# A change to a kernel

A Trainium2 kernel in Tile for eight cores. Each change is traced through the code before it is run; then its result is given, and at the end why.

## The inputs

From the reference program:

~~~python
D_MODEL = 1024
BATCH = 1
SEQ = 2048
DEPTH = 2
GRID_W = 64
CTX_LEN = 256
BRANCH_W = D_MODEL // 4
D_MIX = 4 * BRANCH_W
MLA_V_DIM = 64
MLA_HEADS = BRANCH_W // MLA_V_DIM
MLA_NOPE_DIM = 64
MLA_ROPE_DIM = 32
MLA_QK_DIM = MLA_NOPE_DIM + MLA_ROPE_DIM
MLA_Q_RANK = 192
MLA_KV_RANK = 128
GQA_HEAD_DIM = 64
GQA_HEADS = BRANCH_W // GQA_HEAD_DIM
GQA_KV_HEADS = GQA_HEADS // 2
CHUNK = 128
CM_GROUPS = 4
CM_GDIM = BRANCH_W // CM_GROUPS
FNET_GROUPS = 4
Q_BLOCK = 128
ROPE_THETA = 10000.0
EPS = 1e-6
IN_SPLITS = (
    MLA_Q_RANK, MLA_KV_RANK, MLA_ROPE_DIM, BRANCH_W,
    GQA_HEADS * GQA_HEAD_DIM, GQA_KV_HEADS * GQA_HEAD_DIM, GQA_KV_HEADS * GQA_HEAD_DIM, BRANCH_W,
    BRANCH_W, BRANCH_W, BRANCH_W,
    BRANCH_W, BRANCH_W,
)
IN_WIDTH = sum(IN_SPLITS)
SPLIT_IDX = tuple(sum(IN_SPLITS[: i + 1]) for i in range(len(IN_SPLITS) - 1))
kernel_name = "hybrid_parallel_groups_mla_gqa_gmlp_fnet_dit"
_drawn_inputs = setup_float32
def setup_float32(seed: int = 0) -> dict:
    key = jax.random.key(0)
    ks = jax.random.split(key, 24)
    f32 = jnp.float32
    def nrm(k, shape, scale):
        return jax.random.normal(k, shape, f32) * scale
    def gain(k, shape):
        return 1.0 + 0.02 * jax.random.normal(k, shape, f32)
    L, D = DEPTH, D_MODEL
    return {
        "x": nrm(ks[0], (BATCH, SEQ, D), 1.0),
        "c": nrm(ks[1], (BATCH, D), 1.0),
        "ctx": nrm(ks[2], (BATCH, CTX_LEN, D), 1.0),
        "c_ctx": nrm(ks[3], (D,), 1.0),
        "norm_g": gain(ks[4], (L, D)),
        "w_mod": nrm(ks[5], (L, D, 3 * D), 0.5 * D ** -0.5),
        "b_mod": nrm(ks[6], (L, 3 * D), 0.02),
        "w_in": nrm(ks[7], (L, D, IN_WIDTH), D ** -0.5),
        "mla_q_norm": gain(ks[8], (L, MLA_Q_RANK)),
        "mla_w_uq": nrm(ks[9], (L, MLA_Q_RANK, MLA_HEADS * MLA_QK_DIM), MLA_Q_RANK ** -0.5),
        "mla_kv_norm": gain(ks[10], (L, MLA_KV_RANK)),
        "mla_w_ukv": nrm(ks[11], (L, MLA_KV_RANK, MLA_HEADS * (MLA_NOPE_DIM + MLA_V_DIM)), MLA_KV_RANK ** -0.5),
        "mla_qn": gain(ks[12], (L, MLA_QK_DIM)),
        "mla_kn": gain(ks[13], (L, MLA_QK_DIM)),
        "gqa_qn": gain(ks[14], (L, GQA_HEAD_DIM)),
        "gqa_kn": gain(ks[15], (L, GQA_HEAD_DIM)),
        "cm_ln_g": gain(ks[16], (L, BRANCH_W)),
        "cm_ln_b": nrm(ks[17], (L, BRANCH_W), 0.02),
        "cm_w_s": nrm(ks[18], (L, CM_GROUPS, CHUNK, CHUNK), CHUNK ** -0.5),
        "cm_b_s": gain(ks[19], (L, CM_GROUPS, CHUNK)),
        "fnet_w": nrm(ks[20], (L, BRANCH_W, BRANCH_W), BRANCH_W ** -0.5),
        "w_out": nrm(ks[21], (L, D_MIX, D), D_MIX ** -0.5),
    }
def setup_float32(seed=0):
    import zlib
    import numpy as np
    out = dict(_drawn_inputs(seed))
    spreads = {}
    factors = {'ctx': 8.0,
     'c_ctx': 8.0,
     'norm_g': 7.781,
     'b_mod': 2.866,
     'mla_q_norm': 21.376,
     'mla_w_uq': 5.269,
     'mla_kv_norm': 24.051,
     'mla_qn': 8.0,
     'mla_kn': 8.0,
     'gqa_qn': 8.0,
     'gqa_kn': 8.0,
     'cm_ln_g': 8.0,
     'cm_ln_b': 8.0,
     'cm_b_s': 8.0}
    for name, (base, spread) in spreads.items():
        noise = np.random.default_rng([zlib.crc32(name.encode()), seed]).standard_normal(out[name].shape)
        drawn = base * np.exp(spread * noise) if base else spread * noise
        out[name] = __import__('jax').numpy.asarray(drawn.astype(out[name].dtype))
    for name, factor in factors.items():
        out[name] = (out[name] * factor).astype(out[name].dtype)
    return out
def setup_inputs():
    return {k: jnp.asarray(v).astype(jnp.bfloat16) for k, v in setup_float32(0).items()}
~~~

## The kernel

This version passes the check below. Parts that the changes do not touch are left out, as marked.

~~~python
import contextlib
import numpy as np
import ml_dtypes
import concourse.bass as bass
from concourse import mybir
from concourse.libnrt import PhysicalAddress
from concourse.replica_groups import get_dma_mask_from_physical, logical_to_physical_core_id
BF = mybir.dt.bfloat16
F32 = mybir.dt.float32
HF = mybir.dt.float16
ALU = mybir.AluOpType
ACTF = mybir.ActivationFunctionType
# ... lines 13 to 17 left out
VW = 646
# ... lines 19 to 34 left out
def _consts():
    off, parts = {}, []
    pos = 0
    def add(name, a):
# ... lines 39 to 43 left out
        parts.append(b)
    add("ident", np.eye(128))
# ... lines 46 to 109 left out
def kernel(tc, ins, outs):
    nc = tc.nc
    ins = {k: v[tuple(slice(None) for _ in v.shape)] for k, v in ins.items()}
# ... lines 113 to 130 left out
    ):
# ... lines 132 to 135 left out
        ring = {"m": 0, "free": [0, 1, 2]}
        banks = {}
        def A(shape=(128, 512), dt=F32, hold=False):
            i = ring["free"].pop(0)
            t = ps.tile(list(shape), dt, name="psa", offset=2048 * i)
            if hold:
                banks[id(t)] = i
            else:
                ring["free"].append(i)
            return t
        def rel(t):
            ring["free"].append(banks.pop(id(t)))
# ... lines 148 to 153 left out
        def after(ins_, prev, sync=True):
# ... lines 155 to 199 left out
        def load_w(l, names, W):
            ds_ = []
            for nm in names:
# ... lines 203 to 206 left out
                ds_.append(d_)
            return ds_
        def load_w4(l, W, part):
# ... lines 210 to 212 left out
            for a, b in (((512, 768),), ((0, 512), (768, 1024)))[part]:
                out.append(dma(out=W["w4"][:, :, a:b], in_=ins["w_in"][l, :, 1120 + a : 1120 + b].rearrange("(k p) c -> p k c", p=128)))
# ... lines 215 to 233 left out
        W0, mix = {}, {}
        def C(nm, n, p=128, p_lo=0):
            return cb[p_lo:p, off[nm] : off[nm] + n]
        ident = C("ident", 128)
        ones = C("ones", 128)
        nc.scalar.preload_act_table_set("natural_log_exp_and_others")
        cps = A((128, 1024), BF)
        nc.tensor.transpose(out=cps[:, 0:16], in_=vc0[:, :], identity=C("ident", 16, 16))
# ... lines 242 to 257 left out
        def mod_vec(l):
            mp = A()
# ... lines 260 to 265 left out
        def amod(l):
            for cnd in range(2):
                nc.vector.scalar_tensor_tensor(
                    out=Amod[:, l, cnd, :], in0=modc[l][:, 8:16, cnd], scalar=1.0, in1=vcg[:, 8 * l : 8 * l + 8], op0=ALU.add, op1=ALU.mult
# ... lines 270 to 272 left out
        def mod_rows():
            tp = A()
            nc.tensor.transpose(out=tp[0:6, 0:128], in_=mods[:, 0, :], identity=idf[:])
# ... lines 276 to 281 left out
        def mod_cols():
            tp = A()
            for R in range(8):
                nc.tensor.transpose(out=tp[:, 6 * R : 6 * R + 6], in_=mrows[:, R, :], identity=idf[0:6, 0:6])
# ... lines 286 to 293 left out
        tabm = cst.tile([96, 2, NT], F32, name="tabms")
        dma(out=tabm[:], in_=tm_d[bass.ds(pid, 1), :, :].rearrange("o p (a t) -> (o p) a t", a=2))
        xT = cst.tile([128, 8, NT], F32, name="xT")
        for k2 in range(4):
            tpx = A((128, 2, 512), BF)
            for kk in range(2):
                k = 2 * k2 + kk
                for h in range(2):
                    nc.tensor.transpose(out=tpx[:, kk, h * 128 : h * 128 + 128], in_=xin[:, h, k * 128 : k * 128 + 128], identity=ident)
                nc.tensor.transpose(out=tpx[:, kk, 256:288], in_=cin[:, k * 128 : k * 128 + 128], identity=C("ident", 32, 32))
            if k2 % 2:
                nc.scalar.copy(xT[:, 2 * k2 : 2 * k2 + 2, :], tpx[:, :, 0:NT])
            else:
                nc.vector.tensor_copy(xT[:, 2 * k2 : 2 * k2 + 2, :], tpx[:, :, 0:NT])
        norm = {"ss": PV()}
        banks[id(norm["ss"])] = 7
        for k2 in range(4):
            sq = st.tile([128, 2, NT], BF, name="sq0", tag="sq0", bufs=4)
            xk2 = xT[:, 2 * k2 : 2 * k2 + 2, :]
            if k2 % 2:
                nc.vector.tensor_mul(sq[:], xk2, xk2)
            else:
                nc.scalar.activation(sq[:], xk2, ACTF.Square)
            for kk in range(2):
                nc.tensor.matmul(norm["ss"][:, 0:NT], lhsT=ones, rhs=sq[:, kk, :], start=k2 + kk == 0, stop=k2 + kk == 4)
        cps = A((128, 1024), BF)
        nc.tensor.transpose(out=cps[:, 0:16], in_=vrg[:, :], identity=C("ident", 16, 16))
        nc.vector.tensor_copy(vcg[:], cps[:, 0:16])
        mod_cols()
        amod(0)
        cps = A((128, 1024), BF)
        nc.tensor.transpose(out=cps[:, 0:64], in_=vr[:, :], identity=C("ident", 64, 64))
        nc.vector.tensor_copy(vc_[:], cps[:, 0:64])
        dma(out=wm[:, 1], in_=ins["w_mod"][1].rearrange("(k p) c -> p k c", p=128))
        Kall = cst.tile([128, 8, 6, NT], HF, name="Kall", tag="Kall")
        Call = nc.dram_tensor("Call", [32, 8, VW + 256], BF, kind="Internal")
        load_w(0, ["w2"], W0)
        load_w4(0, W0, 0)
        dma(out=Kall[96:128].rearrange("p r h t -> p (r h t)"), in_=ki_d[:])
        lng = cst.tile([128, 2, 256], BF, name="lng")
        dma(out=lng[:], in_=ins["cm_ln_g"].partition_broadcast(128))
        lnb = cst.tile([128, 2, 256], BF, name="lnb")
        dma(out=lnb[:], in_=ins["cm_ln_b"].partition_broadcast(128))
        p0 = (pid % 4) * 32
        cbz = cst.tile([128, 4, 128], BF, name="cbz")
        nc.gpsimd.memset(cbz[:], 0.0)
        dma(out=cbz[0:2], in_=ins["cm_b_s"].rearrange("l (j g) p -> g (l j) p", g=2))
        cbc = cst.tile([128, 2, 2, 32], BF, name="cbcz")
        nc.gpsimd.memset(cbc[:], 0.0)
        for g in range(2):
            dma(out=cbc[g : g + 1, :, g, :], in_=ins["cm_b_s"][0:1, :, bass.ds(p0, 32)].rearrange("o (j g) p -> o j g p", g=2)[:, :, g, :])
        vnz = cst.tile([128, 2, 4, 128], BF, name="vnz")
        nc.gpsimd.memset(vnz[:], 0.0)
        load_w(0, ["w3", "w5"], W0)
        dfc = cst.tile([128, 2, 64], BF, name="dfcs")
        dma(out=dfc[:], in_=dfc_d[bass.ds(pid, 1), :, :].rearrange("o p (a t) -> (o p) a t", a=2))
        st_es.close()
        wk = es.enter_context(tc.sbuf_pool(name="wk", bufs=2, reuse_waits="tile"))
        cws = wk.tile([128, 8, 128], BF, name="cws", tag="t10", bufs=1)
        dma(out=cws[:], in_=ins["cm_w_s"].rearrange("l g p q -> p (l g) q"))
        cwc = wk.tile([32, 4, 128], BF, name="cwc", tag="att", bufs=1)
        dma(out=cwc[:], in_=ins["cm_w_s"][0, :, bass.ds(p0, 32), :].rearrange("g p q -> p g q"))
        hot_np = np.zeros((8, 128, 2), np.float32)
        for r in range(8):
            hot_np[r, :, r // 4] = 1
# ... lines 359 to 380 stand in the diff
            nc.scalar.activation(sq[:], xT[:, k, :], ACTF.Square)
            norm["sq", k] = sq
        def sumsq_mm(k):
            if k == 0:
                norm["ss"] = A(hold=True)
            nc.tensor.matmul(norm["ss"][:, 0:NT], lhsT=ones, rhs=norm.pop(("sq", k))[:], start=k == 0, stop=k == 7)
        def layer(l, W):
            last = l == 1
            NQ = 256 if last else NT
            def gcol(i, n=128, lo=0):
                return vc_[lo:n, i : i + 1]
            sm = 96.0 ** -0.5
            sg = 64.0 ** -0.5
            gq = cst.tile([128, 2], F32, name=f"gq{l}", tag="gq")
            nc.vector.tensor_scalar_mul(gq[:, 0:1], gcol(38 + l), sm)
            nc.vector.tensor_scalar_mul(gq[:, 1:2], gcol(42 + l), sg)
            rx = wk.tile([128, NT], F32, name="rx", tag="rx", bufs=1)
            nc.scalar.activation(rx[:], norm["ss"][:, 0:NT], ACTF.Ln, bias=EPS, scale=1.0 / 1024)
            nc.scalar.activation(rx[:], rx[:], ACTF.Exp, scale=-0.5)
            rel(norm["ss"])
            ring["free"] = [0, 1, 2]
            hx = wk.tile([128, 8, NT], HF, name="hx", tag="hx", bufs=1)
            def proj(dst, w, c0, M, n=NT):
                for k in range(8):
                    nc.tensor.matmul(dst, lhsT=w[:, k, c0 : c0 + M], rhs=hx[:, k, 0:n], start=k == 0, stop=k == 7)
            pA = A()
            pBC = MM()
            for k in range(8):
                tx = wk.tile([128, NT], F32, name="tx", tag="tx", bufs=3)
                nc.vector.tensor_mul(tx[:], xT[:, k, :], rx[:])
                Ax, sx = Amod[:, l, 0, k : k + 1], modc[l][:, k, 0:1]
                Ac, sc_ = Amod[:, l, 1, k : k + 1], modc[l][:, k, 1:2]
                nc.scalar.activation(hx[:, k, 0:256], tx[:, 0:256], ACTF.Identity, bias=sx, scale=Ax)
                nc.vector.tensor_scalar(hx[:, k, 256:288], tx[:, 256:288], Ac, sc_, op0=ALU.mult, op1=ALU.add)
                for dst, w, c0, M in ((pBC[:, 0:NT], "w0", 128, 128), (pBC[0:96, 512 : 512 + NT], "w0", 256, 96), (pA[:, 0:NT], "w0", 0, 128)):
                    nc.tensor.matmul(dst, lhsT=W[w][:, k, c0 : c0 + M], rhs=hx[:, k, :], start=k == 0, stop=k == 7)
            def hn_s(P, m, n, gain, tabx, s):
                g = dict(P=P, m=m, n=n)
                g["tab"] = tab = wk.tile([P, 2, m, NT], HF, name="tab", tag="pt", bufs=3)
                g["sq"] = wk.tile([P, m, NT], BF, name="sqh", tag="sq", bufs=2)
                nc.scalar.activation(g["sq"][:, :, 0:n], s, ACTF.Square)
                for i in range(2):
                    nc.vector.scalar_tensor_tensor(out=tab[:, i, :, 0:n], in0=s, scalar=gain, in1=tabx[:, i, 0:n].unsqueeze(1).broadcast_to([P, m, n]), op0=ALU.mult, op1=ALU.mult)
                return g
            def hn_n(g):
                P, m, n = g["P"], g["m"], g["n"]
                g["rs"] = wk.tile([P, m, NT], F32, name="rs_", tag="rs_", bufs=2)
                for j in range(m):
                    p = A()
                    nc.tensor.matmul(p[:, 0:n], lhsT=C("ones", 128, P) if P == 96 else C("oblk", 128), rhs=g["sq"][:, j, 0:n], start=True, stop=True)
                    nc.scalar.activation(g["rs"][:, j, 0:n], p[0:P, 0:n], ACTF.Ln, bias=EPS, scale=1.0 / (96 if P == 96 else 64))
                nc.scalar.activation(g["rs"][:, :, 0:n], g["rs"][:, :, 0:n], ACTF.Exp, scale=-0.5)
            def hn_r(g, out):
                P, m, n, tab = g["P"], g["m"], g["n"], g["tab"]
                rot = MM()[0:P, :].rearrange("p (m t) -> p m t", m=2)
                for j in range(m):
                    nc.tensor.matmul(rot[:, j, 0:n], lhsT=C("ident", P, P), rhs=tab[:, 0, j, 0:n], start=True, stop=False)
                    nc.tensor.matmul(rot[:, j, 0:n], lhsT=C("rtm", 96, 96) if P == 96 else C("rtg", 128), rhs=tab[:, 1, j, 0:n], start=False, stop=True)
                out(rot[:, 0:m, 0:n], g["rs"][:, :, 0:n])
            sqkv = wk.tile([128, NT], BF, name="sqkv", tag="sqs")
            nc.scalar.activation(sqkv[64:128], pBC[64:128, 0:NT], ACTF.Square)
            nc.scalar.activation(sqkv[0:64], pBC[0:64, 512 : 512 + NT], ACTF.Square)
            pk2 = MM()
            def k2_half(a):
                for k in range(a, a + 4):
# ... lines 446 to 451 left out
            sskv = A()
# ... lines 453 to 458 left out
            nc.vector.scalar_tensor_tensor(out=ckvn[64:128], in0=pBC[64:128, 0:NT], scalar=gcol(32 + l, 128, 64), in1=rkv[64:128], op0=ALU.mult, op1=ALU.mult)
            nc.vector.scalar_tensor_tensor(out=ckvn[0:64], in0=pBC[0:64, 512 : 512 + NT], scalar=gcol(32 + l, 64), in1=rkv[0:64], op0=ALU.mult, op1=ALU.mult)
            gk2 = hn_s(128, 1, NT, gcol(44 + l), tabg, pk2[:].rearrange("p (m t) -> p m t", m=2)[:, 0:1, 0:NT])
            sqcq = wk.tile([128, 2, NT], BF, name="sqcq", tag="sqcq", bufs=1)
            nc.scalar.copy(cqs[:, 0, 0:NQ], pA[:, 0:NQ])
            def tok_f(ti):
                t0, tn = ((0, 128), (128, 128), (256, 32))[ti]
                pf = A()
# ... lines 467 to 469 left out
                return nc.scalar.copy(dst, pf[0:tn, 0:256])
            v1w = W["ukv"][:].rearrange("p (h c) -> p h c", h=4)[:, :, 64:128]
            def tok_v(ti):
                t0, tn = ((0, 128), (128, 128), (256, 32))[ti]
                p = A()
# ... lines 475 to 478 left out
                return nc.scalar.copy(dst.rearrange("p (h c) -> p h c", c=65)[:, :, 0:64], p[0:tn, 0:384].rearrange("p (h c) -> p h c", c=64))
            mv = wk.tile([128, 3, 2], F32, name="mv", tag="mv", bufs=1)
            rs = wk.tile([128, 3], F32, name="rs", tag="rs", bufs=1)
            def tok_vn(ti):
                t0, tn = ((0, 128), (128, 128), (256, 32))[ti]
                p = A()
# ... lines 485 to 492 left out
                nc.vector.tensor_scalar(z[0:tn, :], p[0:tn, 0:256], mv[0:tn, ti, 0:1], rs[0:tn, ti : ti + 1], op0=ALU.subtract, op1=ALU.mult)
# ... lines 494 to 500 left out
            def k1_s(h0):
                p = MM()
                for j in range(2):
                    h = h0 + j
                    nc.tensor.matmul(p[0:64, j * 512 : j * 512 + NT], lhsT=W["ukv"][:, h * 128 : h * 128 + 64], rhs=ckvn[:], start=True, stop=True)
                    nc.tensor.matmul(p[64:96, j * 512 : j * 512 + NT], lhsT=cb[64:96, off["ident"] + 64 : off["ident"] + 96], rhs=kr[64:96, :], start=True, stop=True)
# ... lines 507 to 531 left out
            def u_step(j):
                p = A(hold=True)
                for k0 in (0, 4):
                    for k in range(k0, k0 + 4):
                        nc.tensor.matmul(p[:, 0:NQ], lhsT=W["w4"][:, k, 256 + 128 * j : 384 + 128 * j], rhs=hx[:, k, 0:NQ], start=k == 0, stop=k == 7)
                    yield
                nc.scalar.copy(uT[:, j, 0:NQ], p[:, 0:NQ])
                rel(p)
            M12 = wk.tile([128, 2, 2, 256], BF, name="M12", tag="t11", bufs=1)
            def m12_step(i):
                p = A(hold=True)
                nc.tensor.matmul(p[:, 0:256], lhsT=C("cc", 128), rhs=W["fw"][:, i, :], start=True, stop=True)
                nc.tensor.matmul(p[:, 256:512], lhsT=C("sc", 128), rhs=W["fw"][:, i, :], start=True, stop=True)
                yield
                nc.scalar.copy(M12[:, i, :, :], p[:].rearrange("p (a c) -> p a c", a=2))
                rel(p)
            def cq_norm():
                sscq = A()
                nc.tensor.matmul(sscq[:, 0:NQ], lhsT=ones, rhs=sqcq[:, 0, 0:NQ], start=True, stop=False)
                nc.tensor.matmul(sscq[:, 0:NQ], lhsT=C("ones", 128, 64), rhs=sqcq[0:64, 1, 0:NQ], start=False, stop=True)
# ... lines 552 to 555 left out
                nc.vector.scalar_tensor_tensor(out=cqn[:, 0, 0:NQ], in0=cqs[:, 0, 0:NQ], scalar=gcol(34 + l), in1=rcq[:, 0:NQ], op0=ALU.mult, op1=ALU.mult)
                nc.vector.scalar_tensor_tensor(out=cqn[0:64, 1, 0:NQ], in0=cqs[0:64, 1, 0:NQ], scalar=gcol(36 + l, 64), in1=rcq[0:64, 0:NQ], op0=ALU.mult, op1=ALU.mult)
# ... lines 558 to 560 left out
            def gate(i):
                wn, c0 = (("w3", 0), ("w4", 0), ("w4", 768), ("w5", 0))[i // 2]
                p = A(hold=True)
                for k0 in (0, 4):
                    for k in range(k0, k0 + 4):
                        nc.tensor.matmul(p[:, 0:NQ], lhsT=W[wn][:, k, c0 + 128 * (i % 2) : c0 + 128 * (i % 2) + 128], rhs=hx[:, k, 0:NQ], start=k == 0, stop=k == 7)
                    yield
                nc.scalar.copy(G[:, i, 0:NQ], p[:, 0:NQ])
                rel(p)
            def gates_act(a):
                nc.scalar.activation(yT[:, a : a + 2, 0:NQ], G[:, a : a + 2, 0:NQ], ACTF.Tanh, scale=0.5)
                nc.gpsimd.tensor_scalar(yT[:, a : a + 2, 0:NQ], yT[:, a : a + 2, 0:NQ], 1.0, 1.0, op0=ALU.add, op1=ALU.mult)
# ... lines 573 to 581 left out
            tok_v(2)
            hn_r(gk2, out_k2)
            nc.scalar.activation(sqcq[:, 0, 0:NQ], cqs[:, 0, 0:NQ], ACTF.Square)
            nc.scalar.activation(sqcq[0:64, 1, 0:NQ], cqs[0:64, 1, 0:NQ], ACTF.Square)
            hn_n(gkb)
            hn_r(gka, out_k1(0))
            hn_r(gkb, out_k1(2))
            cqn = cq_norm()
            if not last:
                tok_f(2)
                tok_vn(2)
            gqa_ = q1_s(0)
            tok_v(0)
            hn_n(gqa_)
            gqb = q1_s(2)
            tok_v(1)
            hn_r(gqa_, out_q1(0))
            tok_f(1)
            if not last:
                tok_f(0)
            if not last:
                mix["V"] = cst.tile([128, 8, 2 * VW], BF, name="Vall", tag="Vall")
            Vall = mix["V"]
            sh_outs = [Kall[0:96].rearrange("p r h t -> p r (h t)"), Vall[:], Call[:]]
            with tc.collective(replica_groups=GRP, shared_outs=[Kall[0:96], Vall[:], Call[:]] + ([] if last else [modl[1][:]]), sems=3 if last else 4) as cc:
                incs = []
                for src, dst, sem in (
                    (xk[:].rearrange("p h t -> p (h t)"), sh_outs[0], cc.sems[0]),
                    (xc[:], sh_outs[2], cc.sems[2]),
                    (xv[:].rearrange("p h t -> p (h t)"), sh_outs[1], cc.sems[1]),
                    *(() if last else ((mods[:, 1, :], modl[1][:], cc.sems[3]),)),
                ):
                    incs.append(cc.remote_dma_broadcast_einops(dst, src, remote_sem=sem, repeat="R p f -> S p R f"))
                for i, (b, acq) in enumerate(((0, Kall[0:96]), (2, Call[:]), (1, Vall[:]), (3, modl[1][:]))[: len(incs)]):
                    cc.wait_inc(cc.sems[b], incs[i], acquire=[acq])
            Kc = wk.tile([128, 6, 256], HF, name="Kc", tag="Kc", bufs=1)
            nc.gpsimd.tensor_copy(Kc[:].rearrange("p h (r t) -> p h r t", r=8), Kall[:, :, :, 256:288].rearrange("p r h t -> p h r t"))
            vcx = wk.tile([128, 2, VW + 256], BF, name="vcx", tag="vcx", bufs=1)
            gq2 = q2_s()
            hn_n(gqb)
            tok_vn(0)
            hn_r(gqb, out_q1(2))
            hn_n(gq2)
            tok_vn(1)
            hn_r(gq2, out_q2)
            nc.scalar.preload_act_table_set("exp_and_others")
            for i in range(4):
                dma(out=vcx[32 * i : 32 * i + 32, :, :], in_=Call[:].rearrange("p (n i) c -> p n i c", i=4)[:, :, i, :])
            if not last:
                load_w4(0, W, 1)
                load_fw(0, W)
            def dfx_load():
                mix["dfx"] = dfx = cst.tile([128, 8, 2, 256], BF, name="dfxs", tag="w1")
                dma(out=dfx[:], in_=df_d[bass.ds(pid, 1), :, :].rearrange("o p (a b t) -> (o p) a b t", a=8, b=2))
            ring["free"] += [3, 4, 5, 6, 7]
            def cm(j):
                wsT = mix["w"][0]
                p = A(hold=True)
                for half in range(2):
                    o = p[:, half * 128 : half * 128 + 128]
                    for g in (2 * j, 2 * j + 1):
                        nc.tensor.matmul(o, lhsT=vnz[:, half, g, :], rhs=wsT[:, l * 4 + g, :], start=g == 2 * j, stop=False)
                    nc.tensor.matmul(o, lhsT=C("sel", 128), rhs=cbz[:, 2 * l + j, :], start=False, stop=True)
                yield
                us = wk.tile([128, NT], BF, name="us", tag="us")
# ... lines 647 to 654 stand in the diff
            def kvh(h):
                return h if h < 4 else 4 + (h - 4) // 2
            def k_pass2(h, kt):
                if kt < 16:
                    R, half = kt // 2, kt % 2
                    return Kall[:, R, kvh(h), half * 128 : half * 128 + 128]
                n = kt - 16
                return Kc[:, kvh(h), n * 128 : n * 128 + 128]
            def qa(h):
                return (qm[:, h, :], 96) if h < 4 else (qg[:, h - 4, :], 64)
            def vh(h, kt):
                o = kvh(h) * 65
                if kt < 16:
                    return vx(kt)[:, o : o + 65]
                return vcx[:, kt - 16, o : o + 65]
            extra = {}
# ... lines 671 to 676 stand in the diff
                h, half = r // 2, r % 2
                q, _ = qa(h)
                if c == 0:
                    mxs[r] = wk.tile([128, 5], F32, name="mx", tag="mx", bufs=2)
                n = 512 if c < 4 else 256
                p = Ss[r, c] = A(hold=True)
                rhs = Kall[:, 2 * c : 2 * c + 2, kvh(h), 0:256] if c < 4 else Kc[:, kvh(h), :]
                nc.tensor.matmul(p[:, 0:n], lhsT=q[:, half * 128 : half * 128 + 128], rhs=rhs, start=True, stop=True)
                nc.vector.tensor_reduce(mxs[r][:, c : c + 1], p[:, 0:n], axis=AX.X, op=ALU.max)
                if c == 4:
                    nms[r] = wk.tile([128, 1], F32, name="nmr", tag="nmr", bufs=3)
                    nc.vector.tensor_reduce(nms[r][:], mxs.pop(r)[:], axis=AX.X, op=ALU.max, negate=True)
            def ex(r, c):
                n = 512 if c < 4 else 256
                if c == 4:
                    Ps[r] = wk.tile([128, 2304], BF, name="P", tag="pt", bufs=3)
                p = Ss.pop((r, c))
                nc.scalar.activation(Ps[r][:, 512 * c : 512 * c + n], p[:, 0:n], ACTF.Exp, bias=nms[r][:])
                rel(p)
                if c == 3:
                    if r % 4 == 2:
                        pt = cst.tile([128, 18, 128], BF, name="PT", tag="w0")
                    elif r in (3, 7):
                        pt = cst.tile([128, 18, 128], BF, name="PT", tag="w1")
                    elif r % 4 == 3:
                        pt = wk.tile([128, 18, 128], BF, name="PT", tag="hx", bufs=1)
                    else:
                        pt = wk.tile([128, 18, 128], BF, name="PT", tag="rs_", bufs=2)
                    pts[r] = pt
                    nc.sync.dma_start_transpose(out=pt[:], in_=Ps.pop(r)[:])
            def pv(r, c, s):
                h, half = r // 2, r % 2
                pt = pts[r]
                if c == 0:
                    pvt[0] = A((128, 65), hold=True)
                o = pvt[0][:]
                for kt in range(4 * c, min(4 * c + 4, 18)):
                    nc.tensor.matmul(o, lhsT=pt[:, kt, :], rhs=vh(h, kt), start=kt == 0, stop=kt == 17)
                if c == 4:
# ... lines 716 to 726 stand in the diff
                    nc.tensor.transpose(out=tpo[:, half * 128 : half * 128 + 128], in_=att[:, half, i * 128 : i * 128 + 128], identity=ident)
                yield
                nc.vector.tensor_mul(yT[:, i, 0:256], tpo[:], G[:, i, 0:256])
                rel(tpo)
            FE = cst.tile([128, 4, 2, 256], BF, name="FE", tag="w2")
            AB = wk.tile([128, 2, 2, 256], BF, name="AB", tag="t10", bufs=1)
            fv = Vall[:].rearrange("p r (h c) -> p r h c", h=2)[:, :, :, 390:646]
            dft = {}
            def fold():
                nc.gpsimd.tensor_add(FE[:], fv[:, 0:4], fv[:, 4:8])
                nc.gpsimd.tensor_sub(fv[:, 4:8], fv[:, 0:4], fv[:, 4:8])
            def dft_step(i):
                if i == 0:
                    dft[0], dft[1] = A(hold=True), A(hold=True)
                ct, par, q = i // 4, (i // 2) % 2, i % 2
                for kt in range(4 * q, 4 * q + 4):
                    src = FE[:, kt // 2, kt % 2, :] if par == 0 else fv[:, 4 + kt // 2, kt % 2, :]
                    nc.tensor.matmul(dft[ct][:, par * 256 : par * 256 + 256], lhsT=src[:, ct * 128 : ct * 128 + 128], rhs=mix["dfx"][:, kt, par, :], start=kt == 0, stop=kt == 7)
            def dft_out():
                for ct in range(2):
                    nc.scalar.copy(AB[:, ct].rearrange("p m (s two) -> p two m s", two=2), dft[ct][:].rearrange("p (two m s) -> p two m s", two=2, m=2))
                    rel(dft[ct])
            def dft_fin(j):
                p = A(hold=True)
                i = 0
                for ct in range(2):
                    for m in range(2):
                        nc.tensor.matmul(p[:, 0:256], lhsT=M12[:, ct, m, j * 128 : j * 128 + 128], rhs=AB[:, ct, m, :], start=i == 0, stop=i == 3)
                        i += 1
                yield
                nc.vector.tensor_mul(yT[:, 6 + j, 0:256], p[:, 0:256], G[:, 6 + j, 0:256])
                rel(p)
            cx = {}
            def ctx_s1(hb):
                p = A(hold=True)
                for i in range(4):
                    h = 4 * hb + i
                    q, P = qa(h)
                    nc.tensor.matmul(p[32 * i : 32 * i + 32, 0:256], lhsT=q[:, 256:288], rhs=Kc[:, kvh(h), :], start=True, stop=True)
                yield
                cx[hb] = wk.tile([128, 1], HF, name="nmc", tag="nm")
                nc.vector.tensor_reduce(cx[hb][:], p[:, 0:256], axis=AX.X, op=ALU.max, negate=True)
                rel(p)
            def ctx_row(hb):
                rowp = A(hold=True)
                P = 96 if hb == 0 else 64
                nc.tensor.matmul(rowp[P : P + 1, 0:128], lhsT=cx[hb][:], rhs=ident, start=True, stop=True)
                yield
                dst = (qm if hb == 0 else qg)[P : P + 1, :, 256:288]
                nc.vector.tensor_copy(dst, rowp[P : P + 1, 0:128].rearrange("p (h t) -> p h t", h=4))
                rel(rowp)
            def ctx_s2():
                p = A(hold=True)
                for h in range(8):
                    q, P = qa(h)
                    for n in range(2):
                        o = (h * 2 + n) * 32
                        nc.tensor.matmul(p[:, o : o + 32], lhsT=k_pass2(h, 16 + n), rhs=q[:, 256:288], start=True, stop=True)
                yield
                cx["pt"] = wk.tile([128, 16, 32], BF, name="ptc", tag="ptc", bufs=1)
                nc.scalar.activation(cx["pt"][:], p[:].rearrange("p (a b) -> p a b", b=32), ACTF.Exp)
                cx["att"] = wk.tile([32, 512], BF, name="attc", tag="attc", bufs=1)
                rel(p)
            def ctx_pv(hb):
                pvc = A(hold=True)
                pvv = pvc[0:32, 0:260].rearrange("p (h c) -> p h c", c=65)
                for i in range(4):
                    h = 4 * hb + i
                    for n in range(2):
                        nc.tensor.matmul(pvv[:, i, :], lhsT=cx["pt"][:, h * 2 + n, :], rhs=vh(h, 16 + n), start=n == 0, stop=n == 1)
                yield
                rec = wk.tile([32, 4, 1], F32, name="recc", tag="recc")
                nc.vector.reciprocal(rec[:], pvv[:, :, 64:65])
                nc.vector.tensor_mul(cx["att"][:, hb * 256 : hb * 256 + 256].rearrange("p (h c) -> p h c", c=64), pvv[:, :, 0:64], rec[:].broadcast_to([32, 4, 64]))
                rel(pvc)
            def ctx_tr():
                tpc = A((128, 4, 32), BF, hold=True)
                for i in range(4):
                    nc.tensor.transpose(out=tpc[:, i, :], in_=cx["att"][:, i * 128 : i * 128 + 128], identity=C("ident", 32, 32))
                yield
                nc.vector.tensor_mul(yT[:, 0:4, 256:288], tpc[:], G[:, 0:4, 256:288])
                rel(tpc)
            def ctx_cm(j):
                p = A(hold=True)
                for n in range(2):
                    nc.tensor.matmul(p[:, 0:64], lhsT=vcx[:, n, VW + j * 128 : VW + 128 + j * 128], rhs=mix["w"][1][:, n, 2 * j : 2 * j + 2, :], start=n == 0, stop=False)
                nc.tensor.matmul(p[:, 0:64], lhsT=C("sel", 128), rhs=cbc[:, j, :, :], start=False, stop=True)
                yield
                us = wk.tile([128, NT], BF, name="us", tag="us")
                for g in range(2):
                    o = slice(64 * g, 64 * g + 64)
                    nc.vector.scalar_tensor_tensor(out=us[o, 0:32], in0=p[o, 32 * g : 32 * g + 32], scalar=0.5, in1=uT[o, j, 256:288], op0=ALU.mult, op1=ALU.mult)
                rel(p)
                nc.gpsimd.tensor_mul(yT[:, 4 + j, 256:288], us[:, 0:32], G[:, 4 + j, 256:288])
            def ctx_f1():
                cx["AB"] = wk.tile([128, 2, 64], BF, name="ABc", tag="ABc", bufs=1)
                p = A(hold=True)
                for ct in range(2):
                    for kt in range(2):
                        nc.tensor.matmul(p[:, ct * 64 : ct * 64 + 64], lhsT=vcx[:, kt, 390 + ct * 128 : 518 + ct * 128], rhs=dfc[:, kt, :], start=kt == 0, stop=kt == 1)
                yield
                nc.vector.tensor_copy(cx["AB"][:].rearrange("p a b -> p (a b)"), p[:, 0:128])
                rel(p)
            def ctx_f2():
                p = A(hold=True)
                for j in range(2):
                    i = 0
                    for ct in range(2):
                        for m in range(2):
                            nc.tensor.matmul(p[:, j * 32 : j * 32 + 32], lhsT=M12[:, ct, m, j * 128 : j * 128 + 128], rhs=cx["AB"][:, ct, m * 32 : m * 32 + 32], start=i == 0, stop=i == 3)
                            i += 1
                yield
                nc.vector.tensor_mul(yT[:, 6:8, 256:288], p[:, 0:64].rearrange("p (a b) -> p a b", a=2), G[:, 6:8, 256:288])
                rel(p)
            wo = cst.tile([128, 8, 1024], BF, name=f"wo_{l}", tag="w4")
            wp = {}
            def wo_load(k):
                dma(out=wo[:, k, :], in_=ins["w_out"][l, 128 * k : 128 * k + 128, :])
            def wo_mm(d, ks):
                if d not in wp:
# ... lines 847 to 870 stand in the diff
            at(93, lambda: dft_fin(0))
            at(94, lambda: dft_fin(1))
            for i in range(3):
# ... lines 874 to 888 stand in the diff
                for fn in extra.get(s, []):
                    g = fn()
                    if g is not None:
                        next(g)
                        tails.append(g)
            for g in tails:
                for _ in g:
                    pass
            wo_mm(3, KS)
            for fn in extra.get(100, []) + extra.get(101, []):
                fn()
            g = fin(3)
            next(g)
            wo_mm(4, KS)
            next(g, None)
            if not last:
                nc.scalar.preload_act_table_set("natural_log_exp_and_others")
                next_weights()
            xo, xtm = None, []
            if last:
                xo = wk.tile([128, 8, 256], BF, name="xo", tag="hx", bufs=1)
            def to_tokens(i):
                t = wk.tile([128, 2, 256], BF, name="xtm", tag="xtm", bufs=4)
                tpo = A((128, 2, 256), BF)
                for h in range(2):
                    for d in range(2):
                        nc.tensor.transpose(out=tpo[:, h, d * 128 : d * 128 + 128], in_=xo[:, 2 * i + d, h * 128 : h * 128 + 128], identity=ident)
                nc.scalar.copy(t[:], tpo[:])
                xtm.append(t)
            for d in range(8):
                wo_mm(d, (3,) if d < 5 else KS + (3,))
                p = wp.pop(d)
                rel(p)
                gtx = modc[l][:, 16 + d, 0:1]
                dst = xo[:, d, :] if last else xT[:, d, 0:256]
                nc.vector.scalar_tensor_tensor(out=dst, in0=p[:, 0:256], scalar=gtx, in1=xT[:, d, 0:256], op0=ALU.mult, op1=ALU.add)
                if not last:
                    nc.vector.scalar_tensor_tensor(out=xT[:, d, 256:288], in0=p[:, 256:288], scalar=modc[l][:, 16 + d, 1:2], in1=xT[:, d, 256:288], op0=ALU.mult, op1=ALU.add)
                    sumsq(d)
                    if d:
                        sumsq_mm(d - 1)
                        if d == 7:
                            sumsq_mm(7)
                elif d % 2 == 0 and d:
                    to_tokens(d // 2 - 1)
                elif d == 7:
                    to_tokens(3)
            return xtm
        W1 = {}
        def next_weights():
            load_w(1, ["w0"], W1)
            load_lat(1, W1)
            load_w(1, ["w1", "w2", "w3", "w5"], W1)
            load_fw(1, W1)
        with tc.manual_schedule(engines={ET.PE, ET.DVE, ET.Activation, ET.SP, ET.Pool}):
            layer(0, W0)
            load_w4(1, W1, 0)
            load_w4(1, W1, 1)
        amod(1)
        with tc.manual_schedule(engines={ET.PE, ET.DVE, ET.Activation, ET.SP, ET.Pool}):
            xtm = layer(1, W1)
        ov = outs[0][0].rearrange("(r h p) d -> p r h d", r=8, h=2)
        oA = cst.tile([128, 3, 8, 512], BF, name="oA", tag="Kall")
        oB = cst.tile([128, 8, 512], BF, name="oB", tag="Vall")
        land = [oA[:, 0], oA[:, 1], oA[:, 2], oB[:]]
# ... lines 954 to 968 left out
~~~

## The check

Each version is built for the chip and then run in the instruction-level simulator with its race detector on. The run must end, and the outputs must be finite and agree with the reference within bounds. A version can fail by a data race, a semaphore race, a deadlock, NaN or inf, wrong values, a read of memory that it has not written, or a refusal by the build. The simulator fills memory that was never written with NaN and refuses most reads of bytes that still belong to an earlier tile. Tile gives a tile its slot at its first write; tiles of one tag take their slots in the order in which the code first writes them, while other ready work may be reordered; a deadlock over slots is found when the kernel is built. The race detector takes semaphore waits and drains, with what follows from them, as order. Queue order serves between TensorE's matmuls and transposes, except in the row-tile case below; on another engine it does not order a compute instruction's write after an earlier compute instruction's read, whatever the distance. It also counts as data races, when nothing orders them, two engines on one PSUM bank and 32-partition quadrant, reads included; two matmuls from different row tiles of one tiling mode into one bank and quadrant; and two Pool instructions in which different Q7 cores both read or both write the same 16 partitions, the cores being counted from each operand's start partition. A wait on an engine's compute instruction covers its earlier compute instructions. Most reads of SBUF or PSUM bytes last written under another tensor's name are refused, padding included.

## Change 1, to the kernel above

~~~diff
--- before.py
+++ after.py
@@ -359,22 +359,27 @@
         hot_d = nc.inline_tensor(hot_np, name="hot")
         hot = cst.tile([128, 2], F32, name="hots")
         dma(out=hot[:], in_=hot_d[bass.ds(pid, 1), :, :].rearrange("o p a -> (o p) a"))
-        def token_mix():
-            wsT = cst.tile([128, 8, 128], BF, name="wsT")
-            for g2 in range(2):
-                tpw = A((128, 4, 128), BF)
+        def token_mix(g2):
+            if g2 == 0:
+                mix["w"] = (cst.tile([128, 8, 128], BF, name="wsT"), cst.tile([128, 2, 4, 32], BF, name="wsTn"))
+            wsT, wsTn = mix["w"]
+            if g2 < 2:
+                tpw = A((128, 4, 128), BF, hold=True)
                 for g in range(4):
                     nc.tensor.transpose(out=tpw[:, g, :], in_=cws[:, g2 * 4 + g, :], identity=ident)
+                yield
                 nc.scalar.copy(wsT[:, g2 * 4 : g2 * 4 + 4, :], tpw[:])
-            wsTc = wk.tile([128, 4, 32], BF, name="wsTc", bufs=1)
-            tpw = A((128, 4, 32), BF)
-            for g in range(4):
-                nc.tensor.transpose(out=tpw[:, g, :], in_=cwc[:, g, :], identity=C("ident", 32, 32))
-            nc.scalar.copy(wsTc[:], tpw[:])
-            wsTn = cst.tile([128, 2, 4, 32], BF, name="wsTn")
-            for n in range(2):
-                nc.gpsimd.tensor_scalar(wsTn[:, n, :, :], wsTc[:], hot[:, n : n + 1], 1.0, op0=ALU.mult, op1=ALU.mult)
-            return wsT, wsTn
+                rel(tpw)
+            else:
+                wsTc = wk.tile([128, 4, 32], BF, name="wsTc", bufs=1)
+                tpw = A((128, 4, 32), BF, hold=True)
+                for g in range(4):
+                    nc.tensor.transpose(out=tpw[:, g, :], in_=cwc[:, g, :], identity=C("ident", 32, 32))
+                yield
+                nc.scalar.copy(wsTc[:], tpw[:])
+                rel(tpw)
+                for n in range(2):
+                    nc.gpsimd.tensor_scalar(wsTn[:, n, :, :], wsTc[:], hot[:, n : n + 1], 1.0, op0=ALU.mult, op1=ALU.mult)
         ET = mybir.EngineType
         def sumsq(k):
             sq = wk.tile([128, NT], BF, name="sqx", tag="sqx", bufs=2)
@@ -647,8 +652,7 @@
                 nc.vector.scalar_tensor_tensor(out=us[:, 0:256], in0=p[:, 0:256], scalar=0.5, in1=uT[:, j, 0:256], op0=ALU.mult, op1=ALU.mult)
                 rel(p)
                 nc.gpsimd.tensor_mul(yT[:, 4 + j, 0:256], us[:, 0:256], G[:, 4 + j, 0:256])
-            def mixw():
-                mix["w"] = token_mix()
+            mixw = token_mix
             def vx(kt):
                 R, half = kt // 2, kt % 2
                 return Vall[:, R, half * VW : half * VW + VW]
@@ -671,6 +675,7 @@
             def at(s, *fns):
                 extra.setdefault(s, []).extend(fns)
             mxs, nms, Ss, Ps, pts = {}, {}, {}, {}, {}
+            tails = []
             pvt = {}
             att = wk.tile([128, 2, 512], BF, name="att", tag="att", bufs=1)
             def smax(r, c):
@@ -716,11 +721,14 @@
                     pts.pop(r)
                     acc = pvt.pop(0)
                     def norm_row():
+                        yield
                         rec = wk.tile([128, 1], F32, name="rec", tag="rec")
                         nc.vector.reciprocal(rec[:], acc[:, 64:65])
                         nc.scalar.activation(att[:, half, h * 64 : h * 64 + 64], acc[:, 0:64], ACTF.Copy, scale=rec[:])
                         rel(acc)
-                    at(s + 2, norm_row)
+                    g = norm_row()
+                    next(g)
+                    tails.append(g)
             def fin(i):
                 tpo = A((128, 256), BF, hold=True)
                 for half in range(2):
@@ -847,24 +855,28 @@
                     wp[d] = A(hold=True)
                 for k in ks:
                     nc.tensor.matmul(wp[d][:, 0:NQ], lhsT=wo[:, k, d * 128 : d * 128 + 128], rhs=yT[:, k, 0:NQ], start=k == 4, stop=k == 3)
-            GS = (1, 4, 8, 11, 14, 17, 22, 27, 32, 37)
+            GS = (0, 3, 8, 10, 13, 18, 23, 28, 33, 38)
             KS = (4, 5, 6, 7, 0, 1, 2)
             at(58, dfx_load)
             for n, f in enumerate((lambda: gate(0), lambda: gate(1), lambda: gate(6), lambda: gate(7), lambda: u_step(0), lambda: gate(4), lambda: u_step(1), lambda: gate(5), lambda: gate(2), lambda: gate(3))):
                 at(GS[n], f)
             for a, n in ((0, 1), (6, 3), (4, 7), (2, 9)):
                 at(GS[n] + 3, lambda a=a: gates_act(a))
-            at(GS[9] + 5, lambda: m12_step(0))
-            at(GS[9] + 8, lambda: m12_step(1))
-            at(GS[7] + 6, lambda: cm(0))
-            at(GS[7] + 10, lambda: cm(1))
+            at(30, lambda: m12_step(0))
+            at(35, lambda: m12_step(1))
+            at(40, lambda: cm(0))
+            at(45, lambda: cm(1))
             at(50, fold)
             for k in range(8):
                 at(5 * (k // 2 + 12) + 4, lambda k=k: wo_load(k))
             if not last:
-                at(13, mixw)
-                for n, f in enumerate((lambda: ctx_s1(0), lambda: ctx_s1(1), lambda: ctx_row(0), lambda: ctx_row(1), ctx_s2, lambda: ctx_pv(0), lambda: ctx_pv(1), ctx_tr, lambda: ctx_cm(0), lambda: ctx_cm(1), ctx_f1, ctx_f2)):
-                    at((35, 38, 40, 44, 48, 50, 54, 58, 60, 65, 68, 70)[n], f)
+                for s_, f in (
+                    (6, lambda: mixw(0)), (16, lambda: mixw(1)), (20, lambda: mixw(2)),
+                    (43, lambda: ctx_s1(0)), (48, lambda: ctx_s1(1)), (50, lambda: ctx_row(0)), (55, lambda: ctx_row(1)),
+                    (58, ctx_s2), (60, lambda: ctx_pv(0)), (63, lambda: ctx_pv(1)), (65, ctx_tr),
+                    (68, lambda: ctx_cm(0)), (70, lambda: ctx_cm(1)), (75, ctx_f1), (78, ctx_f2),
+                ):
+                    at(s_, f)
             for i in range(8):
                 at(85 + i // 2, lambda i=i: dft_step(i))
             at(89, dft_out)
@@ -874,15 +886,14 @@
                 at(96 + i, lambda i=i: wo_mm(i, KS))
             LAG = 4
             for i in range(3):
-                at(5 * (4 * i + 4 + LAG) + 3, lambda i=i: fin(i))
-            tails = []
+                at((53, 73, 83)[i], lambda i=i: fin(i))
             for s in range(80 + 5 * LAG):
                 r, c = s // 5, s % 5
+                tails[:] = [g for g in tails if next(g, tails) is not tails]
                 if 1 <= r < 17:
                     ex(r - 1, (4, 0, 1, 2, 3)[c])
                 if r < 16:
                     smax(r, c)
-                tails = [g for g in tails if next(g, tails) is not tails]
                 if r >= LAG:
                     for cc_ in ((), (0, 1), (2, 3, 4), (), ())[c]:
                         pv(r - LAG, cc_, s)
~~~

### Trace

1. Hunks in order.
 - `token_mix(g2)` becomes a generator in three parts. `wsT` and `wsTn` are made at part 0, and each part holds one PSUM bank across a `yield`.
 - `mixw = token_mix`.
 - `tails = []` moves ahead of `pv`.
 - `norm_row` becomes a generator queued in `tails` instead of running at `s + 2`.
 - `GS` changes, and `m12_step`, `cm`, the three mix parts and the `ctx_*` steps get new slots.
 - `fin` moves to 53, 73, 83. The tails run before `ex`/`smax` and update the list in place.

2. Does the generator protocol hold? `mixw(0)` returns a generator, so `if g is not None: next(g)` runs it to its `yield`, and the next step's sweep finishes it. `norm_row` yields first, gets its `next(g)` inside `pv`, and its body runs one step later. `pv` appends to the closure's list. `tails[:] = [...]` keeps that object, so the append and the sentinel test `is not tails` see one list. No `pv` runs inside the sweep, so nothing is appended while it iterates.

3. Can `ring["free"].pop(0)` meet an empty list? The loop has eight banks: [0, 1, 2] plus 3 to 7.
 - Scores: s=0..4 hold 1 to 5. From s=5, `ex` releases one before `smax` takes one, so the count stays 5. At s=80..84 it falls 4, 3, 2, 1, 0.
 - The accumulator: `pv` runs chunks (0, 1) at c=1 and (2, 3, 4) at c=2. It is held at s=21, 22, 26, 27 and so on, and released at the start of c=3.
 - Extras: a gate or `u_step` has two yields, so it holds s and s+1: 0-1, 3-4, 8-9, 10-11, 13-14, 18-19, 23-24, 28-29, 33-34, 38-39. Single-yield items hold one step: 6, 16, 20, 30, 35, 40, 43, 45, 48, 50, 53, 55, 58, 60, 63, 65, 68, 70, 73, 75, 78, 83, 93, 94. None of these intervals overlap.
 - From s=20 on, all those holds sit on c=3, 4 or 0, when no accumulator is live. The peak is therefore 6 of 8.
 - At 85..88 `dft` holds two banks plus the accumulator, with no scores left. At 96..98 three `wp` banks plus one accumulator fit.

4. Can the two-part gate sum be disturbed by another group's `start`? The gate's bank is off the free list until `rel(p)`, so no other matmul writes it between k=3 and k=4. The Trainium skill's PSUM page says a `first_mm` clears bits only in its own bank and quadrants, so the score matmuls in other banks leave the partial sum alone. The accumulator is protected the same way between c=1 and c=2.

5. Are banks safe at handover? In `token_mix` and `norm_row` each `rel` stands after the last reader in code: the ACT copy for `tpw`, and for `acc` the DVE reciprocal followed by the ACT copy. That ACT copy reads `rec`, so it follows the reciprocal and the two engines do not read the bank at once. The next tenant's matmul stands later in code than both reads, and Tile's tile release depends on all accessors.

6. Does sharing of tags turn into a cycle under the manual order?
 - `cwc` and `att` share "att" with `bufs=1`. The last read of `cwc` is the transpose at s=20. `att` is first written by row 0's `norm_row`: `pv` ends at s=22, body at s=23. The transposes come three steps earlier and do not depend on `att`.
 - `cws` and `AB` share "t10". The reads of `cws` are at 6 and 16, and `AB` is first written at 89.
 - `M12` on "t11" is first written at 31 instead of 43. Any other tenants would be in left-out lines. Of the tiles the loop still reads, `uT` was read at 47 in the old order, after the old `M12` write, so it cannot be that tenant.

7. The other slots reused in the loop.
 - `hx` goes to PT at r=11, s=64; the last gate reads `hx` at 39.
 - "w1": PT 7 is written at 44 and read up to s=57; `dfx_load` is at 58.
 - "w4": the last gate read is 39, the first `wo_load` is 64.
 - "w2": `FE` is written at 50, unchanged.
 All later tenants stand after their predecessors' reads.

8. Is every value written before its new read?
 - `gates_act(0)` at 6: gate 1 copies at 5. `gates_act(6)` at 13: gate 7 copies at 12. `gates_act(4)` at 31: gate 5 copies at 30. `gates_act(2)` at 41: gate 3 copies at 40.
 - `cm(0)` at 40 needs `wsT` (copies at 7 and 17), `uT` (15 and 25) and G 4:6 (31). All are earlier. Layer 1 reuses `mix["w"]`, and `wsT` carries both layers' eight groups.
 - `mixw(1)` at 16 unpacks `mix["w"]` set at 6. `wsTn` is written at 21 and read by `ctx_cm` at 68.

9. The context chain: `ctx_s1` 43 and 48 give `cx[0]` at 44 and `cx[1]` at 49. `ctx_row` at 50 and 55 write their rows at 51 and 56. `ctx_s2` is at 58 with `cx["pt"]` at 59, `ctx_pv` 60 and 63 write at 61 and 64, `ctx_tr` is at 65. `ctx_f1` at 75 writes at 76 and `ctx_f2` reads at 78; `M12` is done at 36. `ctx_s1(1)` now precedes the row write as before, and it reads `qg` only.

10. Does `fin` read `att` after its four rows? `fin(i)` needs rows 4i..4i+3. Row 4i+3 finishes `pv` at s=20i+37 and writes `att` at 20i+38: 38, 58, 78 against 53, 73, 83. Row 15 writes at 98, and `fin(3)` is after the loop. The loop over slots 100 and 101 now finds nothing and loses nothing. `wo_mm(i, KS)` at 96 reads `yT` 0..2, written by 84, and 6, 7 by 95.

11. Are new operands legal? The transposes, ACT copies and Pool multiplies are the old ones. `wsTc` is in SBUF, so Pool touches no PSUM. `wsT` and `wsTn` carry distinct names and are created once, so the two tiles are the same two allocations as before.

12. Forecast: no fault found. The riskiest spot is the bank held by `norm_row` together with a held gate or context bank. It is closed by the slots avoiding c=1 and c=2, and by the sweep that releases before `smax` allocates. The second is `cwc` under "att", closed by 20 preceding 23. What remains uncertain is the left-out tag tenants. A pass is expected.

Verdict before the run: it passes the check (chance of passing: 88 in 100).

### Result

The version passed the check.

## Why change 1 passed

A near version deadlocked:

~~~text
concourse.bass_interp.DeadlockException: Deadlock detected!
Tile att_748 (needed by I-963, InstActivation from kernel.py::727) is waiting for a slot of tag 'att' (without tag= or offset=, a tile's tag is its name) of pool 'wk' (bufs=1); all of that tag's slots are held by cwc_317.
Tile psa_980 (needed by I-981, InstMatmult from kernel.py::689) is waiting for a slot of tag 'offset=0 bytes=2048 bufs=1 align_bytes=32' of pool 'ps' (bufs=1); all of that tag's slots are held by psa_938.
If the tiles on a line above must be live at the same time, raise bufs= for their tag or give some of them another tag.
[cut]
~~~

From that version to this one:

~~~diff
--- before.py
+++ after.py
@@ -872,5 +872,5 @@
             if not last:
                 for s_, f in (
-                    (15, lambda: mixw(0)), (20, lambda: mixw(1)), (25, lambda: mixw(2)),
+                    (6, lambda: mixw(0)), (16, lambda: mixw(1)), (20, lambda: mixw(2)),
                     (43, lambda: ctx_s1(0)), (48, lambda: ctx_s1(1)), (50, lambda: ctx_row(0)), (55, lambda: ctx_row(1)),
                     (58, ctx_s2), (60, lambda: ctx_pv(0)), (63, lambda: ctx_pv(1)), (65, ctx_tr),
~~~

The place most likely to break is the one slot of tag `att` in pool `wk` (`bufs=1`), shared by `cwc` and `att`. The last readers of `cwc` are the TensorE transposes in `token_mix(2)`. Row 0's `pv` ends at s=22, so the s=23 sweep runs `norm_row`, whose ACT copy is the first write of `att`. `(20, lambda: mixw(2))` puts the transposes three steps before that write in the manual order.

The near version differs only in `(15, ...)`, `(20, ...)`, `(25, lambda: mixw(2))`, which puts the transposes two steps after it. The message says `att_748`, needed by an ACT instruction, waits while `cwc_317` holds the slot, and a matmul, by its place the one in `smax`, waits for a bank held by `psa_938`. Likely ACT, stopped at `att`, could not go on to release score or accumulator banks, so TensorE stopped before it reached the transposes that would free `cwc`. The message does not say what `psa_938` is.

The rule comes from the message and the fixed order of `tc.manual_schedule`: under one slot, the old tile's last reader must not stand behind work that needs the new tile's first write. Before the change, `at(13, mixw)` protected the slot against `at(s + 2, norm_row)`, which was 24 for row 0.

On a chip. No chip run of this version is shown, and a pass in the simulator leaves that open.

The trace in hindsight. Step 6 decided it: `cwc` last read at 20, `att` first written at 23. That is exactly the pair the near version reversed. Step 6 also holds a false number: "`uT` was read at 47 in the old order". Old `cm(1)` stood at 27 + 10 = 37, so its body read `uT` at 38, before the old `M12` write at 43. The conclusion survives by another line: old `ctx_cm(1)` at 65 read `uT` at 66.

The "t11" tenants rest on left-out lines, and so does the "G 4:6 (31)" of step 8, since the printed part of `gates_act` writes only `yT`. The pass settles both doubts for the simulator. The bank counts in step 3 recount correctly.

To carry over. When steps of a manually ordered schedule are moved, check for each `bufs=1` tag that the old tile's last reader still comes before the new tile's first write, counting the extra step that a generator's `yield` adds.
